# A change to a kernel

A Trainium2 kernel in Tile for eight cores. Each change is traced through the code before it is run; then its result is given, and at the end why.

## The reference

~~~python
import jax, jax.numpy as jnp
from jax import lax
import numpy as np
D_MODEL = 1024
BATCH = 1
SEQ = 512
DEPTH = 1
DEC_BATCH = 1
DEC_SEQ = 1024
PAST_LEN = 128
N_FOURIER_GROUPS = 4
FOURIER_GROUP_DIM = 128
FOURIER_WIDTH = N_FOURIER_GROUPS * FOURIER_GROUP_DIM
N_RET_HEADS = 8
RET_QK_DIM = 64
RET_V_DIM = 128
RET_QK_WIDTH = N_RET_HEADS * RET_QK_DIM
RET_V_WIDTH = N_RET_HEADS * RET_V_DIM
CHUNK = 128
ROPE_THETA = 10000.0
D_FF = 2816
CONV_WIDTH = 3
NORM_EPS = 1e-6
GN_EPS = 1e-5
IN_SPLITS = [FOURIER_WIDTH, RET_QK_WIDTH, RET_QK_WIDTH, RET_V_WIDTH, RET_V_WIDTH, D_MODEL, D_MODEL]
IN_WIDTH = sum(IN_SPLITS)
kernel_name = "hybrid_fnet_retention_convglu_encoder"
def rms_norm(x, g):
    xf = x.astype(jnp.float32)
    y = xf * lax.rsqrt(jnp.mean(xf * xf, axis=-1, keepdims=True) + NORM_EPS)
    return (y * g.astype(jnp.float32)).astype(x.dtype)
def rotary(x):
    s, d = x.shape[1], x.shape[-1]
    inv = ROPE_THETA ** (-jnp.arange(0, d, 2, dtype=jnp.float32) / d)
    ang = jnp.arange(s, dtype=jnp.float32)[:, None] * inv[None, :]
    cos = jnp.cos(ang)[None, :, None, :]
    sin = jnp.sin(ang)[None, :, None, :]
    xf = x.astype(jnp.float32)
    x1, x2 = xf[..., : d // 2], xf[..., d // 2:]
    return jnp.concatenate([x1 * cos - x2 * sin, x1 * sin + x2 * cos], axis=-1)
def fourier_mix(f):
    b, s, _ = f.shape
    fg = f.reshape(b, s, N_FOURIER_GROUPS, FOURIER_GROUP_DIM).astype(jnp.float32)
    y = jnp.fft.fft2(fg, axes=(1, 3), norm="ortho").real
    return y.reshape(b, s, FOURIER_WIDTH).astype(f.dtype)
def retention_direction(q, k, v, log_gamma, include_diag):
    b, s, h, dk = q.shape
    dv = v.shape[-1]
    n_chunks = s // CHUNK
    def chunks(t):
        return t.reshape(b, n_chunks, CHUNK, h, t.shape[-1]).transpose(1, 0, 3, 2, 4)
    qc, kc, vc = chunks(q), chunks(k), chunks(v)
    pos = jnp.arange(CHUNK, dtype=jnp.float32)
    diff = pos[:, None] - pos[None, :]
    mask = (diff >= 0) if include_diag else (diff > 0)
    inner_decay = jnp.where(mask[None], jnp.exp(log_gamma[:, None, None] * jnp.maximum(diff, 0.0)[None]), 0.0)
    q_decay = jnp.exp(log_gamma[:, None] * (pos + 1.0)[None])[..., None]
    k_decay = jnp.exp(log_gamma[:, None] * (CHUNK - 1.0 - pos)[None])[..., None]
    chunk_decay = jnp.exp(log_gamma * CHUNK)[:, None, None]
    def step(state, inp):
        qi, ki, vi = inp
        scores = jnp.einsum('bhqd,bhkd->bhqk', qi, ki) * inner_decay
        o = jnp.einsum('bhqk,bhke->bhqe', scores, vi) + jnp.einsum('bhqd,bhde->bhqe', qi * q_decay, state)
        state = chunk_decay * state + jnp.einsum('bhkd,bhke->bhde', ki * k_decay, vi)
        return state, o
    s0 = jnp.zeros((b, h, dk, dv), jnp.float32)
    _, o = lax.scan(step, s0, (qc, kc, vc))
    return o.transpose(1, 0, 3, 2, 4).reshape(b, s, h, dv)
def bidirectional_retention(q, k, v, g, decay_logit):
    b, s = q.shape[0], q.shape[1]
    log_gamma = jax.nn.log_sigmoid(decay_logit.astype(jnp.float32))
    qr = rotary(q) * (RET_QK_DIM ** -0.5)
    kr = rotary(k)
    vf = v.reshape(b, s, N_RET_HEADS, RET_V_DIM).astype(jnp.float32)
    o_fwd = retention_direction(qr, kr, vf, log_gamma[0], True)
    o_bwd = retention_direction(qr[:, ::-1], kr[:, ::-1], vf[:, ::-1], log_gamma[1], False)[:, ::-1]
    o = o_fwd + o_bwd
    mu = jnp.mean(o, axis=-1, keepdims=True)
    var = jnp.mean(jnp.square(o - mu), axis=-1, keepdims=True)
    o = (o - mu) * lax.rsqrt(var + GN_EPS)
    return o.reshape(b, s, RET_V_WIDTH).astype(v.dtype) * jax.nn.silu(g)
def encoder_layer(x, norm1_g, w_in, w_four_proj, w_ret_proj, w_out, ret_decay_logit,
                  norm2_g, w_up, conv_w, conv_b, w_down):
    b, s, _ = x.shape
    u = rms_norm(x, norm1_g)
    proj = u @ w_in
    f, q, k, v, g_ret, g_a, g_b = jnp.split(proj, list(np.cumsum(IN_SPLITS[:-1])), axis=-1)
    branch_a = fourier_mix(f) @ w_four_proj
    q = q.reshape(b, s, N_RET_HEADS, RET_QK_DIM)
    k = k.reshape(b, s, N_RET_HEADS, RET_QK_DIM)
    branch_b = bidirectional_retention(q, k, v, g_ret, ret_decay_logit) @ w_ret_proj
    merged = jax.nn.sigmoid(g_a) * branch_a + jax.nn.sigmoid(g_b) * branch_b
    x = x + merged @ w_out
    u2 = rms_norm(x, norm2_g)
    h_gate, h_val = jnp.split(u2 @ w_up, 2, axis=-1)
    hp = jnp.pad(h_gate, ((0, 0), (1, 1), (0, 0)))
    h_conv = hp[:, :-2] * conv_w[0] + hp[:, 1:-1] * conv_w[1] + hp[:, 2:] * conv_w[2] + conv_b
    x = x + (jax.nn.gelu(h_conv, approximate=False) * h_val) @ w_down
    return x
def setup_float32(seed: int = 0) -> dict:
    key = jax.random.key(0)
    ks = jax.random.split(key, 16)
    f32 = jnp.float32
    gamma0 = 1.0 - 2.0 ** (-5.0 - np.arange(N_RET_HEADS, dtype=np.float32))
    logit0 = jnp.asarray(np.log(gamma0 / (1.0 - gamma0)).astype(np.float32))
    decay_logit = logit0[None, None, :] + 0.05 * jax.random.normal(ks[7], (DEPTH, 2, N_RET_HEADS), f32)
    return {
        "x_prompt": jax.random.normal(ks[0], (BATCH, SEQ, D_MODEL), f32),
        "x_sample": jax.random.normal(ks[1], (DEC_BATCH, DEC_SEQ, D_MODEL), f32),
        "norm1_g": 1.0 + 0.02 * jax.random.normal(ks[2], (DEPTH, D_MODEL), f32),
        "w_in": jax.random.normal(ks[3], (DEPTH, D_MODEL, IN_WIDTH), f32) * D_MODEL ** -0.5,
        "w_four_proj": jax.random.normal(ks[4], (DEPTH, FOURIER_WIDTH, D_MODEL), f32) * FOURIER_WIDTH ** -0.5,
        "w_ret_proj": jax.random.normal(ks[5], (DEPTH, RET_V_WIDTH, D_MODEL), f32) * RET_V_WIDTH ** -0.5,
        "w_out": jax.random.normal(ks[6], (DEPTH, D_MODEL, D_MODEL), f32) * D_MODEL ** -0.5,
        "ret_decay_logit": decay_logit,
        "norm2_g": 1.0 + 0.02 * jax.random.normal(ks[8], (DEPTH, D_MODEL), f32),
        "w_up": jax.random.normal(ks[9], (DEPTH, D_MODEL, 2 * D_FF), f32) * D_MODEL ** -0.5,
        "conv_w": jax.random.normal(ks[10], (DEPTH, CONV_WIDTH, D_FF), f32) * CONV_WIDTH ** -0.5,
        "conv_b": 0.01 * jax.random.normal(ks[11], (DEPTH, D_FF), f32),
        "w_down": jax.random.normal(ks[12], (DEPTH, D_FF, D_MODEL), f32) * D_FF ** -0.5,
        "final_norm_g": 1.0 + 0.02 * jax.random.normal(ks[13], (D_MODEL,), f32),
    }
def reference_float32(x_prompt, x_sample, norm1_g, w_in, w_four_proj, w_ret_proj, w_out, ret_decay_logit,
              norm2_g, w_up, conv_w, conv_b, w_down, final_norm_g):
    def trunk(x):
        for l in range(DEPTH):
            x = encoder_layer(x, norm1_g[l], w_in[l], w_four_proj[l], w_ret_proj[l], w_out[l],
                              ret_decay_logit[l], norm2_g[l], w_up[l], conv_w[l], conv_b[l], w_down[l])
        return rms_norm(x, final_norm_g)
    y_prompt = trunk(x_prompt)
    y_sample = trunk(x_sample)
    return (y_prompt, y_sample)
_drawn_inputs = setup_float32
def setup_float32(seed=0):
    import zlib
    import numpy as np
    out = dict(_drawn_inputs(seed))
    spreads = {}
    factors = {'norm1_g': 3.409, 'norm2_g': 4.077, 'conv_b': 23.395, 'final_norm_g': 7.509}
    for name, (base, spread) in spreads.items():
        noise = np.random.default_rng([zlib.crc32(name.encode()), seed]).standard_normal(out[name].shape)
        drawn = base * np.exp(spread * noise) if base else spread * noise
        out[name] = __import__('jax').numpy.asarray(drawn.astype(out[name].dtype))
    for name, factor in factors.items():
        out[name] = (out[name] * factor).astype(out[name].dtype)
    return out
def setup_inputs():
    return {k: jnp.asarray(v).astype(jnp.bfloat16) for k, v in setup_float32(0).items()}
def reference(**inputs):
    out = reference_float32(**{k: v.astype(jnp.float32) for k, v in inputs.items()})
    return jax.tree.map(lambda v: v.astype(jnp.bfloat16), out)
~~~

## The kernel

This version passes the check below. Parts that the changes do not touch are left out, as marked.

~~~python
import math
import ml_dtypes
import numpy as np
import concourse.bass as bass
import concourse.tile as tile
from concourse import mybir
from concourse.libnrt import (
    PhysicalAddress,
    get_dma_mask_from_physical,
    logical_to_physical_core_id,
)
BF = mybir.dt.bfloat16
F32 = mybir.dt.float32
I32 = mybir.dt.int32
AF = mybir.ActivationFunctionType
OP = mybir.AluOpType
AX = mybir.AxisListType
NCOL = 1542
PB = 2
SB = 516
XN = 1584
XPB = 16
XSB = 544
def input_shard_spec():
    return {"ret_decay_logit": (None, None, ("core_a", "core_b", "hbm"))}
def _tables():
    t = {}
    inv = 10000.0 ** (-np.arange(0, 64, 2, dtype=np.float64) / 64)
    ang = np.arange(1024)[:, None] * inv[None, :]
    c, s = np.cos(ang), np.sin(ang)
    rope = np.concatenate([c, -s, s], axis=1)
    t["rope"] = rope.reshape(8, 128, 96).transpose(1, 0, 2).astype(ml_dtypes.bfloat16)
    a = 2 * np.pi * ((np.arange(256)[:, None] * np.arange(512)[None, :]) % 512) / 512
    tab = np.stack([np.cos(a), -np.sin(a)], 0).reshape(2, 2, 128, 512)
    t["fs"] = tab.transpose(2, 0, 1, 3).astype(ml_dtypes.bfloat16)
    p1 = 2 * np.pi * np.arange(512) / 1024
    p2 = 2 * np.pi * np.arange(256) / 512
    tw = np.concatenate(
        [np.cos(p1).reshape(4, 128), np.cos(p2).reshape(2, 128), np.sin(p1).reshape(4, 128), np.sin(p2).reshape(2, 128)], 0
    )
    t["tw"] = tw.T.astype(np.float32)
    a = 2 * np.pi * ((np.arange(128)[:, None] * np.arange(128)[None, :]) % 128) / 128
    cc, ss = np.cos(a) / math.sqrt(128), np.sin(a) / math.sqrt(128)
    t["ch"] = np.concatenate(
        [cc[:, 64:65], cc[:, 0:32], 0 * ss[:, 64:65], ss[:, 0:32], cc[:, 32:33], cc[:, 32:64], -ss[:, 32:33], ss[:, 32:64]], 1
    ).astype(ml_dtypes.bfloat16)
    j = np.arange(128)[:, None].astype(np.float64)
    i = np.arange(128)[None, :].astype(np.float64)
    eq = np.where(j < 64, i + 1, 128 - i)
    pos = np.concatenate([eq, np.maximum(i - j, 0), np.maximum(j - i, 0), 127 - j, j, t.pop("tw")], 1)
    t["pos"] = pos.astype(np.float32)
    t["pair4"] = (np.equal.outer(np.arange(128) % 32, np.arange(128) % 32) / 1024).astype(np.float32)
    t["pair"] = (np.equal.outer(np.arange(128) % 64, np.arange(128) % 64) / 1024).astype(np.float32)
    mk = np.zeros((128, 2, 2, 66))
    mk[np.arange(65), 0, 0, np.arange(1, 66)] = 1
    mk[127, 0, 1, 0] = 1
    mk[np.arange(63, 128), 1, 0, np.arange(65)] = 1
    mk[0, 1, 1, 65] = 1
    t["mk"] = mk.reshape(128, 264).astype(ml_dtypes.bfloat16)
    t["id"] = np.eye(128).astype(ml_dtypes.bfloat16)
    return t
def _a2a_masks(src_phys, dst_phys):
    taken = 0
    out = {}
    order = sorted(range(8), key=lambda r: bin(get_dma_mask_from_physical(src_phys, dst_phys[r])).count("1"))
    for r in order:
        free = get_dma_mask_from_physical(src_phys, dst_phys[r]) & ~taken
        es = [e for e in range(16) if free >> e & 1][:2]
        assert len(es) == 2
        m = sum(1 << e for e in es)
        taken |= m
        out[r] = m
    return out
def kernel(tc: tile.TileContext, ins: dict, outs: list) -> None:
    nc = tc.nc
    tabs = {k: nc.inline_tensor(v, name="tab_" + k) for k, v in _tables().items()}
    x_p, x_s = ins["x_prompt"], ins["x_sample"]
    w_in = ins["w_in"]
# ... lines 79 to 81 left out
    ):
        A1, A2, BB, CC = 0, 49920, 49920 + 90112, 49920 + 90112 + 49152
        cnt = [0]
        def at(off, shape, dt, name):
            return big.tile(shape, dt, name=name, offset=off)
        class Bump:
            def __init__(self, off, end):
                self.off, self.end = off, end
            def __call__(self, shape, dt, name):
                n = int(np.prod(shape[1:])) * mybir.dt.size(dt)
                n = (n + 31) // 32 * 32
                t = at(self.off, shape, dt, name)
                self.off += n
                assert self.off <= self.end, (name, self.off, self.end)
                return t
        def mm():
            cnt[0] += 1
            return ps.tile([128, 512], F32, name=f"mm{cnt[0]}", tag="mm", bufs=8)
        def tr():
            return mm()[:].bitcast(BF).rearrange("p (a b) -> p a b", b=128)
# ... lines 102 to 108 left out
        ta = c([128, 8, 196], BF, "ta")
        tb = c([128, 8, 196], BF, "tb")
        yrecv = c([128, 4, 196], BF, "yrecv")
        rrecv = c([128, 8, 196], BF, "rrecv")
# ... lines 113 to 128 left out
        wv = a([128, 8, 128], BF, "wv")
        qq = at(o_raw, [128, 12, 128], BF, "qq")
        zk = at(o_raw + 3072, [128, 12, 64], BF, "zk")
        o_t = a.off
        wfT = a([128, 8, 128], BF, "wfT")
        vrows = a([128, 128], BF, "vrows")
        vrows1 = a([128, 128], BF, "vrows1")
        chn = a([128, 66], BF, "chn")
        mk = a([128, 132], BF, "mk")
        kf0 = a([128, 12, 128], BF, "kf0")
        kb0 = a([128, 12, 128], BF, "kb0")
        wall = a([128, 8, 322], BF, "wall")
        fsT = a([128, 2, 2, 512], BF, "fsT")
        lhsC = a([128, 6, 128], BF, "lhsC")
        lhsS = a([128, 6, 128], BF, "lhsS")
        lc2 = a([128, 6, 128], BF, "lc2")
        ls2 = a([128, 6, 128], BF, "ls2")
        ftm = a([128, 3, 4, 66], BF, "ftm")
        rope = a([128, 8, 96], BF, "rope")
        rtmp = [a([128, 4, 128], BF, f"rtmp{i}") for i in range(4)]
        pos = a([128, 398], F32, "pos")
        tw = pos[:, 386:398]
        rob = a([128, 196], BF, "rob")
        dtm = a([128, 128], F32, "dtm")
        qdec = a([128, 128], BF, "qdec")
        dmat = a([128, 128], BF, "dmat")
        proj = a([128, 12, 322], BF, "proj")
        qkT = a([128, 3, 8, 128], BF, "qkT")
        qfbT = a([128, 12, 128], BF, "qfbT")
        sT = a([128, 12, 128], BF, "sT")
        S = a([128, 12, 128], F32, "S")
        Sb = a([128, 12, 128], BF, "Sb")
        o_osq = a.off
        osq = [a([128, 4, 128], BF, f"osq{i}") for i in range(2)]
        rtok = [a([128, 4, 128], BF, f"rtok{i}") for i in range(2)]
        ybuf = a([64, NCOL], BF, "ybuf")
        o_rbuf = a.off
        rbuf = a([128, NCOL], BF, "rbuf")
        wg = [at(BB + 8192 * i, [128, 8, 512], BF, f"wg{i}") for i in range(6)]
        wfour = at(A1 + 25344, [128, 4, 1024], BF, "wfour")
        wret = at(A1 + 25344 + 8192, [128, 8, 1024], BF, "wret")
        wout = at(A1, [128, 8, 1024], BF, "wout")
        sc = nc.scalar
        sy = nc.sync
        ve = nc.vector
        gp = nc.gpsimd
# ... lines 175 to 177 left out
        ve.memset(wz[:], 0.0)
        gp.dma_start(out=ident[:], in_=tabs["id"][:, :])
        gp.dma_start(out=vrows1[0:8, :], in_=ins["norm1_g"][0].rearrange("(k p) -> k p", p=128))
        gp.dma_start(out=lgb[:], in_=ins["ret_decay_logit"][0].rearrange("a b -> b a").to_broadcast([128, 2]))
        sy.dma_start_transpose(out=xT[:, :, XSB : XSB + 128], in_=x_s[0, 0:128, :])
        gp.memset(nexp[:], math.e)
        gp.memset(S[:, 0, :], 0.0)
# ... lines 185 to 196 left out
        def xload(i, n=2):
            src = x_s[0, 128 * i : 128 * (i + n), :] if i < 8 else x_p[0, 128 * (i - 8) : 128 * (i - 8 + n), :]
            sy.dma_start_transpose(out=xT[:, :, xoff[i] : xoff[i] + 128 * n], in_=src)
        pa_ = sc.partition_id()
        sc.dma_start(out=wqk[:, :, 0:64], in_=w_k[:, :, bass.ds(pa_ * 64 + 512, 64)])
        sc.dma_start(out=wqk[:, :, 64:128], in_=w_k[:, :, bass.ds(pa_ * 64 + 1024, 64)])
        sc.dma_start(out=wv[:], in_=w_k[:, :, bass.ds(pa_ * 128 + 1536, 128)])
        ps_ = sy.partition_id()
        sy.dma_start(out=chn[:], in_=tabs["ch"][:, bass.ds((ps_ % 2) * 66, 66)])
        xload(1, 1)
        sy.dma_start_transpose(
            out=wfT[:].rearrange("p k d -> p (k d)").unsqueeze(1), in_=w_in[0][:, bass.ds((ps_ // 2) * 128, 128)]
        )
        pid = ve.partition_id()
        xload(2, 1)
        xload(3, 1)
        sy.dma_start(out=pos[:], in_=tabs["pos"][:, :])
        xload(4)
        xload(6)
        sy.dma_start(out=rope[:], in_=tabs["rope"][:, :, :])
        xload(8)
        xload(10)
        sy.dma_start(out=mk[:], in_=tabs["mk"][:, bass.ds((ps_ % 2) * 132, 132)])
        def load_wg(i, eng=sy):
            c0 = 2560 + (512 * i + 1024) % 3072
            eng.dma_start(out=wg[i][:], in_=w_k[:, :, c0 : c0 + 512])
        load_wg(0)
        sy.dma_start(out=fsT[:], in_=tabs["fs"][:, :, :, :])
        load_wg(1)
        sy.dma_start(out=vrows[8:16, :], in_=ins["norm2_g"][0].rearrange("(k p) -> k p", p=128))
        sy.dma_start(out=vrows[16:82, :], in_=ins["conv_w"][0].flatten().rearrange("(k p) -> k p", p=128))
        sy.dma_start(out=vrows[82:104, :], in_=ins["conv_b"][0].rearrange("(k p) -> k p", p=128))
        load_wg(2)
        def load_k(w, nm, eng=sy, k0=0, k1=8):
            src = ins[nm][0].rearrange("(k p) n -> p k n", p=128)
            for k in range(k0, k1, 2):
                eng.dma_start(out=w[:, k : k + 2, :], in_=src[:, k : k + 2, :])
        def load_late():
            for i in (3, 4, 5):
                load_wg(i)
            src = ins["w_four_proj"][0].rearrange("(g c) n -> c g n", c=128)
            for p0, r0, n in ((0, 64, 1), (1, 0, 32), (33, 97, 31), (64, 96, 1), (65, 32, 32), (97, 65, 31)):
                sy.dma_start(out=wfour[p0 : p0 + n, :, :], in_=src[r0 : r0 + n, :, :])
            load_k(wret, "w_ret_proj", k1=2)
        def rsq(y, v, eps, eng=ve):
            n = y.shape[-1]
            eng.tensor_scalar(out=y, in0=v, scalar1=eps, scalar2=None, op0=OP.add)
            gp.tensor_tensor(out=y, in0=y, in1=nhalf[0 : y.shape[0], 0:n], op=OP.pow)
        g1 = vecs[:, 104:112]
        g2 = vecs[:, 8:16]
        lgx = small[:, 0:2]
        lab = small[:, 2:4]
        labs = small[:, 12:14]
        lg = small[:, 4:6]
        lgq = small[:, 6:7]
        kd = small[:, 7:9]
        g128 = small[:, 9:10]
        ln8 = vecs[:, 112:113]
        ve.memset(ln8, -math.log(8.0))
        def decay():
            ve.scalar_tensor_tensor(out=labs, in0=lgb[:], scalar=-1.0, in1=lgb[:], op0=OP.mult, op1=OP.min)
            ve.tensor_scalar(out=lgx, in0=lgb[:], scalar1=0.0, scalar2=None, op0=OP.min)
            gp.tensor_tensor(out=lab, in0=nexp[:], in1=labs, op=OP.pow)
            sc.activation(out=lab, in_=lab, func=AF.Ln, bias=1.0)
            gp.tensor_tensor(out=lg, in0=lgx, in1=lab, op=OP.subtract)
            gp.tensor_copy(out=lgq[0:64], in_=lg[0:64, 0:1])
            gp.tensor_copy(out=lgq[64:128], in_=lg[64:128, 1:2])
        def decay_tables():
            sc.activation(out=g128, in_=lgq, func=AF.Exp, scale=128.0)
            sc.activation(out=qdec[:], in_=pos[:, 0:128], func=AF.Exp, scale=lgq, bias=ln8)
            ve.tensor_scalar(out=dtm[:], in0=pos[:, 128:256], scalar1=lg[:, 0:1], scalar2=None, op0=OP.mult)
            ve.scalar_tensor_tensor(
                out=dtm[:], in0=pos[:, 256:384], scalar=lg[:, 1:2], in1=dtm[:], op0=OP.mult, op1=OP.add
            )
            sc.activation(out=dmat[:], in_=dtm[:], func=AF.Exp, bias=ln8)
            sc.activation(out=kd[:, 0:1], in_=pos[:, 384:385], func=AF.Exp, scale=lg[:, 0:1])
            sc.activation(out=kd[:, 1:2], in_=pos[:, 385:386], func=AF.Exp, scale=lg[:, 1:2])
        wps = mm()
        def warm(n):
            for _ in range(n):
                pe.matmul(wps[:], lhsT=ones[:], rhs=wz[:], start=True, stop=True)
        vmean = small[:, 16:24]
        wsc = at(o_osq + 1024, [128, 128], BF, "wsc")
        def wall_prep():
            vp = tr()
            pe.transpose(vp[:, 0, 0:8], vrows1[0:8, :], ident[0:8, 0:8])
            ve.tensor_copy(out=g1, in_=vp[:, 0, 0:8])
            gp.tensor_tensor(
                out=wall[:, 4:6, 66:194], in0=wqk[:, 4:6, :], in1=g1[:, 4:6].unsqueeze(2).to_broadcast([128, 2, 128]), op=OP.mult
            )
            for k in range(4):
                ve.tensor_scalar(out=wall[:, k, 66:194], in0=wqk[:, k, :], scalar1=g1[:, k : k + 1], scalar2=None, op0=OP.mult)
            for k in range(6, 8):
                sc.activation(out=wall[:, k, 66:194], in_=wqk[:, k, :], func=AF.Copy, scale=g1[:, k : k + 1])
        def wall_v():
            for k in range(5, 8):
                sc.activation(out=wsc[:], in_=wv[:, k, :], func=AF.Copy, accum_out=vmean[:, k : k + 1])
            ve.tensor_reduce(out=vmean[:, 0:5], in_=wv[:, 0:5, :], axis=AX.X, op=OP.add)
            ve.scalar_tensor_tensor(
                out=vmean[:, 0:5], in0=vmean[:, 0:5], scalar=-1.0 / 128, in1=g1[:, 0:5], op0=OP.mult, op1=OP.mult
            )
            for k in range(5):
                ve.tensor_scalar(
                    out=wall[:, k, 194:322], in0=wv[:, k, :], scalar1=g1[:, k : k + 1], scalar2=vmean[:, k : k + 1],
                    op0=OP.mult, op1=OP.add,
                )
                if k == 0:
                    ve.scalar_tensor_tensor(
                        out=vmean[:, 5:8], in0=vmean[:, 5:8], scalar=-1.0 / 128, in1=g1[:, 5:8], op0=OP.mult, op1=OP.mult
                    )
            for k in range(5, 8):
                sc.activation(
                    out=wall[:, k, 194:322], in_=wv[:, k, :], func=AF.Identity, scale=g1[:, k : k + 1], bias=vmean[:, k : k + 1]
                )
        def wall_f():
            wms = []
            for half in range(2):
                wm = mm()
                for k in range(4):
                    pe.matmul(wm[:, 66 * k : 66 * (k + 1)], lhsT=wfT[:, 4 * half + k, :], rhs=chn[:], start=True, stop=True)
                wms.append(wm)
            for half in range(2):
                ve.tensor_tensor(
                    out=wall[:, 4 * half : 4 * half + 4, 0:66],
                    in0=wms[half][:, 0:264].rearrange("p (k n) -> p k n", k=4),
                    in1=g1[:, 4 * half : 4 * half + 4].unsqueeze(2).to_broadcast([128, 4, 66]),
                    op=OP.mult,
                )
        def vecs_prep():
            vp = tr()
            pe.transpose(vp[:, 0, :], vrows[:], ident[:])
            ve.tensor_copy(out=vecs[:, 0:104], in_=vp[:, 0, 0:104])
# ... lines 329 to 333 left out
        def sqa(j, eng):
            o = xoff[2 * j]
            xs = xT[:, :, o : o + 256]
            if eng is sc:
                sc.activation(out=sq8[j % 3][:], in_=xs, func=AF.Square)
            else:
                eng.tensor_tensor(out=sq8[j % 3][:], in0=xs, in1=xs, op=OP.mult)
        def sqh(*js):
            for j in js:
                ve.tensor_tensor(out=sq4[j % 2][:], in0=sq8[j % 3][:, 0:4, :], in1=sq8[j % 3][:, 4:8, :], op=OP.add)
            for j in js:
                ve.tensor_tensor(out=sq2[j % 2][:], in0=sq4[j % 2][:, 0:2, :], in1=sq4[j % 2][:, 2:4, :], op=OP.add)
            for j in js:
                o = xoff[2 * j]
                ve.tensor_tensor(out=sqsum[:, o : o + 256], in0=sq2[j % 2][:, 0, :], in1=sq2[j % 2][:, 1, :], op=OP.add)
        def rst_mm(lo):
            q = mm()
            for t in range(lo, lo + 4):
                pe.matmul(q[:, t - lo : t - lo + 1], lhsT=sqsum[:, xoff[t] : xoff[t] + 128], rhs=mcol[:], start=True, stop=True)
            y = small[:, rcol[lo] : rcol[lo] + 4]
            ve.tensor_scalar(out=y, in0=q[:, 0:4], scalar1=1e-6, scalar2=None, op0=OP.add)
        def rst_pow(lo):
            y = small[:, rcol[lo] : rcol[lo] + 4]
            gp.tensor_tensor(out=y, in0=y, in1=nhalf[:], op=OP.pow)
        def rst(lo):
            rst_mm(lo)
            rst_pow(lo)
        pps = {}
        def pmm(t, ks=range(8), c0=0, c1=322):
            if t not in pps:
                pps[t] = mm()
            p = pps[t]
            for k in ks:
                pe.matmul(
                    p[:, c0:c1], lhsT=xT[:, k, xoff[t] : xoff[t] + 128], rhs=wall[:, k, c0:c1], start=k == 0, stop=k == 7
                )
        def pev(t):
            sc.activation(out=proj[:, t, :], in_=pps[t][:, 0:322], func=AF.Copy, scale=small[:, rcol[t] : rcol[t] + 1])
        rcnt = [0]
        def ropes(t0, c0):
# ... lines 374 to 377 left out
            def half(h):
                return lambda: ve.tensor_tensor(
                    out=b4[:, :, h::2, :], in0=src[:, :, 1 - h :: 2, :],
                    in1=rope[:, c0 : c0 + 4, 32 + 32 * h : 64 + 32 * h].unsqueeze(2).to_broadcast([128, 4, 2, 32]), op=OP.mult,
                )
            def add(o, lo, en):
                return lambda: en.tensor_tensor(out=o, in0=a_[:, :, lo : lo + 64], in1=b_[:, :, lo : lo + 64], op=OP.add)
            return [
                lambda: ve.tensor_tensor(
# ... lines 387 to 390 left out
                half(1),
                add(zk[:, t0 : t0 + 4, :], 64, ve),
                add(qq[:, t0 : t0 + 4, 0:64], 0, ve),
                add(qq[:, t0 : t0 + 4, 64:128], 0, gp),
            ]
        def run(fs):
            for f_ in fs:
                f_()
        def kfb(t0, en, which=None):
            for d in (0, 1) if which is None else (which,):
                o = (kf0, kb0)[d][:, t0 : t0 + 4, 64 * d : 64 * d + 64]
                en.tensor_scalar(out=o, in0=zk[:, t0 : t0 + 4, :], scalar1=kd[:, d : d + 1], scalar2=None, op0=OP.mult)
        def ret_tp(t0):
            p = tr()
            for i in range(4):
                pe.transpose(p[:, i, :], qq[:, t0 + i, :], ident[:])
            for i in range(2):
                pe.transpose(p[:, 4 + i, :], zk[:, t0 + 2 * i : t0 + 2 * i + 2, :].rearrange("p a b -> p (a b)"), ident[:])
            g = t0 // 4
            sc.activation(out=qkT[:, g, 0:6, :], in_=p[:, 0:6, :], func=AF.Copy)
        def ret_qfb(t0):
            ve.tensor_tensor(
                out=qfbT[:, t0 : t0 + 4, :], in0=qkT[:, t0 // 4, 0:4, :],
                in1=qdec[:].unsqueeze(1).to_broadcast([128, 4, 128]), op=OP.mult,
            )
# ... lines 416 to 430 left out
        def ret_kv(t0, n):
            kvs = kv_ps[t0] = []
            for g in range(n // 4):
                p = mm()
                for i in range(4):
                    t, u = t0 + 4 * g + i, t0 + n - 1 - (4 * g + i)
                    if 4 * g + i == n - 1:
                        break
                    sl = p[:, 128 * i : 128 * (i + 1)]
                    pe.matmul(sl[0:64], lhsT=kf0[:, t, 0:64], rhs=proj[:, t, 194:322], start=True, stop=True)
                    pe.matmul(sl[64:128], lhsT=kb0[:, u, 64:128], rhs=proj[:, u, 194:322], start=True, stop=True)
                kvs.append(p)
        def ret_state(t0, i):
            ve.scalar_tensor_tensor(
                out=S[:, t0 + i + 1, :], in0=S[:, t0 + i, :], scalar=g128,
                in1=kv_ps[t0][i // 4][:, 128 * (i % 4) : 128 * (i % 4 + 1)], op0=OP.mult, op1=OP.add,
            )
        def ret_sb(t0, n):
            ve.tensor_copy(out=Sb[0:64, t0 : t0 + n, :], in_=S[0:64, t0 : t0 + n, :])
            sc.activation(out=Sb[64:128, t0 : t0 + n, :], in_=S[64:128, t0 : t0 + n, :][:, ::-1, :], func=AF.Copy)
# ... lines 451 to 466 left out
        def ret_back(t0, u):
            p = tr()
            for i in range(4):
                pe.transpose(p[:, i, :], rtok[u][:, i, :], ident[:])
            sc.activation(
                out=rbuf[:, coff[t0] : coff[t0] + 512], in_=p[:, 0:4, :].rearrange("p t n -> p (t n)"), func=AF.Copy, scale=0.5
            )
        def fourier_pre(t0, n, l0, en):
# ... lines 475 to 480 left out
            def part(ap, c0):
                return ap[:, :, c0 + 2 : c0 + 33][:, :, ::-1]
            fs = []
            E = lambda **kw: fs.append(lambda: en.tensor_tensor(**kw))
            E(out=lc[:, :, 0:33], in0=f0[:, :, 0:33], in1=f1[:, :, 0:33], op=OP.add)
            E(out=lc[:, :, 33:64], in0=part(f0, 0), in1=part(f1, 0), op=OP.add)
            E(out=ls[:, :, 0:33], in0=f0[:, :, 33:66], in1=f1[:, :, 33:66], op=OP.add)
            fs.append(lambda: en.tensor_scalar(out=ls[:, :, 33:64], in0=ls[:, :, 2:33][:, :, ::-1], scalar1=-1.0, scalar2=None, op0=OP.mult))
            E(out=o, in0=f0, in1=f1, op=OP.subtract)
            E(out=m1, in0=o, in1=tw[:, l0 : l0 + h].unsqueeze(2).to_broadcast([128, h, 66]), op=OP.mult)
            E(out=m2, in0=o, in1=tw[:, 6 + l0 : 6 + l0 + h].unsqueeze(2).to_broadcast([128, h, 66]), op=OP.mult)
            E(out=lc[:, :, 64:97], in0=m1[:, :, 0:33], in1=m2[:, :, 33:66], op=OP.subtract)
            E(out=lc[:, :, 97:128], in0=part(m1, 0), in1=part(m2, 33), op=OP.add)
            E(out=ls[:, :, 64:97], in0=m2[:, :, 0:33], in1=m1[:, :, 33:66], op=OP.add)
            E(out=ls[:, :, 97:128], in0=part(m2, 0), in1=part(m1, 33), op=OP.subtract)
            for d_, s_ in ((lc2, lc), (ls2, ls)):
                E(out=d_[:, l0 : l0 + q, :], in0=s_[:, 0:q, :], in1=s_[:, q:h, :], op=OP.add)
                E(out=d_[:, l0 + q : l0 + h, :], in0=s_[:, 0:q, :], in1=s_[:, q:h, :], op=OP.subtract)
            return fs
        def fourier_mm(n, l0, s0):
# ... lines 501 to 503 left out
            N = 32 * n
# ... lines 505 to 514 left out
            for e in range(2):
# ... lines 516 to 518 left out
                )
        def tok_rstd(sq, y):
            q = mm()
            n = len(sq)
            for e, (lo, hi) in enumerate(((0, 128), (128, 196))):
                for k in range(n):
                    pe.matmul(q[0 : hi - lo, e : e + 1], lhsT=sq[k][:, lo:hi], rhs=mcol[:], start=k == 0, stop=k == n - 1)
            ve.tensor_scalar(out=y[:, 0:1], in0=q[:, 0:1], scalar1=1e-6, scalar2=None, op0=OP.add)
            ve.tensor_scalar(out=y[0:68, 1:2], in0=q[0:68, 1:2], scalar1=1e-6, scalar2=None, op0=OP.add)
            gp.tensor_tensor(out=y, in0=y, in1=nhalf[:, 0:2], op=OP.pow)
        def bcast(y, diag):
            ve.tensor_scalar(out=diag[:, 0:128], in0=ident[:], scalar1=y[:, 0:1], scalar2=None, op0=OP.mult)
            ve.tensor_scalar(out=diag[0:68, 128:196], in0=ident[0:68, 0:68], scalar1=y[0:68, 1:2], scalar2=None, op0=OP.mult)
            q = mm()
            pe.matmul(q[:, 0:128], lhsT=ones[:], rhs=diag[:, 0:128], start=True, stop=True)
            pe.matmul(q[:, 128:196], lhsT=ones[0:68, :], rhs=diag[0:68, 128:196], start=True, stop=True)
            return q
        WS, WP = slice(66, 196), slice(0, 66)
        own = small[:, 120:125]
        def own_xo_s():
            ve.tensor_copy(out=xo[:, :, WS], in_=xT[:, :, bass.ds(pid * 128 + XSB - 1, 130)])
            gp.tensor_tensor(out=uo[:, :, WS], in0=xo[:, :, WS], in1=g1.unsqueeze(2).to_broadcast([128, 8, 130]), op=OP.mult)
        def own_xo_p():
            ve.tensor_copy(out=xo[:, :, WP], in_=xT[:, :, bass.ds(pid * 64 + XPB - 1, 66)])
            gp.tensor_tensor(out=uo[:, :, WP], in0=xo[:, :, WP], in1=g1.unsqueeze(2).to_broadcast([128, 8, 66]), op=OP.mult)
        def own_bc(w):
            q = mm()
            pe.matmul(q[:, 0 : w.stop - w.start], lhsT=ones[:], rhs=dg[:, w], start=True, stop=True)
            sc.activation(out=rob[:, w], in_=q[:, 0 : w.stop - w.start], func=AF.Copy)
        def own_dg_s():
            ve.tensor_copy(out=own[:, 0:3], in_=rs_s[:, bass.ds(pid, 3)])
            for lo, hi, i, e in ((67, 195, 1, slice(0, 128)), (66, 67, 0, slice(127, 128)), (195, 196, 2, slice(0, 1))):
                ve.tensor_scalar(out=dg[:, lo:hi], in0=ident[:, e], scalar1=own[:, i : i + 1], scalar2=None, op0=OP.mult)
        def own_dg_p():
            ve.tensor_copy(out=own[:, 3:4], in_=rs_p[:, bass.ds(pid // 2 + 1, 1)])
            ve.tensor_copy(out=own[:, 4:5], in_=rs_p[:, bass.ds(pid // 2 + (pid % 2) * 2, 1)])
            ve.tensor_scalar(out=dg[:, WP], in0=mk[:, 0:66], scalar1=own[:, 3:4], scalar2=None, op0=OP.mult)
            ve.scalar_tensor_tensor(out=dg[:, WP], in0=mk[:, 66:132], scalar=own[:, 4:5], in1=dg[:, WP], op0=OP.mult, op1=OP.add)
        def own_uo(w):
            n = w.stop - w.start
            ve.tensor_tensor(out=uo[:, :, w], in0=uo[:, :, w], in1=rob[:, w].unsqueeze(1).to_broadcast([128, 8, n]), op=OP.mult)
        gps = {}
        def gate_mm(m, w, es=(0, 1)):
            p = gps.setdefault(m, None) or mm()
            gps[m] = p
            for e in es:
                mt = m + e
                for k in range(8):
                    pe.matmul(
                        p[:, 196 * e + w.start : 196 * e + w.stop],
                        lhsT=wg[mt // 4][:, k, 128 * (mt % 4) : 128 * (mt % 4 + 1)],
                        rhs=uo[:, k, w], start=k == 0, stop=k == 7,
                    )
        def gate(m, w=slice(0, 196), es=(0, 1)):
            gate_mm(m, w, es)
            p = gps[m]
            dst_t = (ta, tb, sgr)[m // 8]
            j = m % 8
            p3 = p[:, 0:392].rearrange("p (e n) -> p e n", e=2)
            sc.activation(out=dst_t[:, j : j + 2, :], in_=p3, func=AF.Tanh, scale=0.5)
            if m >= 16:
                ve.scalar_tensor_tensor(
                    out=sgr[:, j : j + 2, :], in0=sgr[:, j : j + 2, :], scalar=1.0, in1=p3, op0=OP.add, op1=OP.mult
                )
        ET = mybir.EngineType
        with tc.manual_schedule(engines={ET.PE, ET.DVE, ET.Activation, ET.Pool}):
            warm(8)
            decay()
            wall_prep()
            warm(4)
            pmm(0, c0=66, c1=194)
            wall_v()
            warm(5)
            pmm(1, c0=66, c1=194)
            wall_f()
            pmm(0, c0=194)
            pmm(1, c0=194)
            pmm(0, c1=66)
            pmm(1, c1=66)
            pmm(2)
            sqa(0, ve)
            sqh(0)
            sqa(1, sc)
            decay_tables()
            sqh(1)
            for z in (rs_s[:, 0:1], rs_s[:, 9:10], rs_p[:, 0:1], rs_p[:, 5:6]):
                gp.memset(z, 0.0)
            pmm(3)
            pmm(4)
            rst(0)
            sqa(2, sc)
            sqa(3, ve)
# ... lines 611 to 658 left out
            with tc.collective(replica_groups=[list(range(8))], shared_outs=[yrecv[:], rrecv[:]], sems=1) as cc:
# ... lines 660 to 674 left out
                ret_kv(8, 4)
                o0 = ret_out(0)
                for i in range(3):
                    ret_state(8, i)
                ret_sb(8, 4)
                o4 = ret_out(4)
                run(fourier_pre(8, 4, 4, ve)[7:])
                o0()
                gate(8)
                o8 = ret_out(8)
                o4()
                fourier_mm(8, 0, SB)
                gate(10)
                ret_back(0, 0)
                fourier_mm(4, 4, PB)
                ret_back(4, 1)
                gate_mm(12, slice(0, 196), (0,))
                o8()
                ret_back(8, 0)
                vecs_prep()
                load_k(wret, "w_ret_proj", sc, 2)
                gate(12, es=(1,))
                load_k(wout, "w_out", sc)
                for arm in tc.SwitchCoreId([mybir.EngineType.Pool], n=256):
                    h = arm.logical % 8
                    base = arm.logical - h
                    phys = [logical_to_physical_core_id(base + r, node_id_4=arm.node_id_4, trn_type="TRN2") for r in range(8)]
                    masks = _a2a_masks(arm.pa.phys, phys)
                    trs = []
                    for r in range(8):
                        pa = PhysicalAddress.from_phys(phys[r])
                        def dst(ap):
                            return bass.Dst(ap, rid=pa.rid, pnc=pa.pnc, write_sem=cc.sems[0].sem)
                        hp = 64 * (h % 2)
                        ps0, ss0 = PB - 1 + 64 * r, SB - 1 + 128 * r
                        trs.append(
                            bass.RemoteDMATransfer(
                                dma_engine_mask=masks[r],
                                pieces=[
                                    ([ybuf[:, ps0 : ps0 + 66]], [dst(yrecv[hp : hp + 64, h // 2, 0:66])]),
                                    ([ybuf[:, ss0 : ss0 + 130]], [dst(yrecv[hp : hp + 64, h // 2, 66:196])]),
                                    ([rbuf[:, ps0 : ps0 + 66]], [dst(rrecv[:, h, 0:66])]),
                                    ([rbuf[:, ss0 : ss0 + 130]], [dst(rrecv[:, h, 66:196])]),
                                ],
                                alu_op=bass.HOSTGEN_ALU_COPY,
                            )
                        )
                    cc.remote_dma_fused(trs)
                cc.wait_inc(cc.sems[0], 16, acquire=[yrecv[:], rrecv[:]], expected_ns=6000)
        with tc.manual_schedule(engines={ET.SP}):
            wu = []
            wu_k = ins["w_up"][0].rearrange("(k p) n -> p k n", p=128)
            for i in range(11):
                o = A2 + 8192 * ((i + (o_rbuf - A2) // 8192) % 11)
                g = at(o, [128, 8, 256], BF, f"wug{i}")
                v = at(o + 4096, [128, 8, 256], BF, f"wuv{i}")
                for t, c0 in ((g, 256 * i), (v, 2816 + 256 * i)):
                    for k in (0, 4):
                        sy.dma_start(out=t[:, k : k + 4, :], in_=wu_k[:, k : k + 4, c0 : c0 + 256])
                wu.append((g, v))
        for m in range(14, 24, 2):
            gate(m)
        for k in range(0, 8, 4):
            ve.tensor_tensor(out=rrecv[:, k : k + 4, :], in0=rrecv[:, k : k + 4, :], in1=sgr[:, k : k + 4, :], op=OP.mult)
        for m in range(8):
            p = mm()
            for k in range(4):
                pe.matmul(p[:, 0:196], lhsT=wfour[:, k, 128 * m : 128 * (m + 1)], rhs=yrecv[:, k, :], start=k == 0, stop=k == 3)
            for k in range(8):
                pe.matmul(p[:, 196:392], lhsT=wret[:, k, 128 * m : 128 * (m + 1)], rhs=rrecv[:, k, :], start=k == 0, stop=k == 7)
            ve.scalar_tensor_tensor(out=ta[:, m, :], in0=ta[:, m, :], scalar=1.0, in1=p[:, 0:196], op0=OP.add, op1=OP.mult)
            ve.scalar_tensor_tensor(out=tb[:, m, :], in0=tb[:, m, :], scalar=1.0, in1=p[:, 196:392], op0=OP.add, op1=OP.mult)
            ve.tensor_tensor(out=ta[:, m, :], in0=ta[:, m, :], in1=tb[:, m, :], op=OP.add)
        b = Bump(BB, BB + 49152)
        hT = b([128, 22, 194], BF, "hT")
        fing = b([128, 512], BF, "fing")
        pair = b([128, 128], F32, "pair")
        NB = (512, 256, 256, 256, 256)
        fing4 = b([128, 256], BF, "fing4")
        pair4 = b([128, 128], F32, "pair4")
        recv = [b([128, n // 128, 1024], BF, f"recv{i}") for i, n in enumerate(NB)]
        for rv in recv:
            gp.memset(rv[:], 0.0)
        epsc = b([128, 1], F32, "epsc")
        gp.memset(epsc[:], 1e-6)
        x2 = xo
        for m in range(8):
            p = mm()
            for k in range(8):
                pe.matmul(p[:, 0:196], lhsT=wout[:, k, 128 * m : 128 * (m + 1)], rhs=ta[:, k, :], start=k == 0, stop=k == 7)
            ve.scalar_tensor_tensor(out=x2[:, m, :], in0=p[:, 0:196], scalar=0.5, in1=xo[:, m, :], op0=OP.mult, op1=OP.add)
            sc.activation(out=uo[:, m, :], in_=x2[:, m, :], func=AF.Copy, scale=g2[:, m : m + 1])
            sc.activation(out=tb[:, m, :], in_=x2[:, m, :], func=AF.Square)
        wd = []
        wd_k = ins["w_down"][0].rearrange("(k p) n -> p k n", p=128)
        for i in range(11):
            d = at(A1 + 4096 * i, [128, 2, 1024], BF, f"wd{i}")
            wd.append(d)
        for i in range(11):
            sy.dma_start(out=wd[i][:], in_=wd_k[:, 2 * i : 2 * i + 2, :])
        fg = ins["final_norm_g"].rearrange("(h n) -> h n", h=2)
        for h in range(2):
            sy.dma_start(out=fing[64 * h : 64 * h + 64, :], in_=fg[h : h + 1, :].to_broadcast([64, 512]))
        sy.dma_start(out=pair[:], in_=tabs["pair"][:, :])
        sy.dma_start(out=pair4[:], in_=tabs["pair4"][:, :])
        fg = ins["final_norm_g"].rearrange("(h n) -> h n", h=4)
        for h in range(4):
            sy.dma_start(out=fing4[32 * h : 32 * h + 32, :], in_=fg[h : h + 1, :].to_broadcast([32, 256]))
        outb = [b([128, n], BF, f"outb{i}") for i, n in enumerate(NB)]
        zb = [b([128, 512], F32, f"zb{i}") for i in range(2)]
        fsq = b([128, 512], BF, "fsq")
        hgs = [b([128, 196], BF, f"hg{i}") for i in range(3)]
        hcs = [b([128, 194], BF, f"hc{i}") for i in range(3)]
        ges = [b([128, 194], BF, f"ge{i}") for i in range(3)]
        fsm = b([128, 32], F32, "fsm")
        r2b = b([128, 196], BF, "r2b")
        def up_mm(i):
            g, v = wu[i // 2]
            cs = slice(128 * (i % 2), 128 * (i % 2) + 128)
            p = mm()
            for k in range(8):
                pe.matmul(p[:, 0:196], lhsT=g[:, k, cs], rhs=uo[:, k, :], start=k == 0, stop=k == 7)
            for k in range(8):
                pe.matmul(p[:, 196:390], lhsT=v[:, k, cs], rhs=uo[:, k, 1:195], start=k == 0, stop=k == 7)
            return p[:, 0:196], p[:, 196:390]
        def up_post(i, pg, pv):
            hg, hc, ge = hgs[i % 3], hcs[i % 3], ges[i % 3]
            def cw(j):
                return vecs[:, 16 + 22 * j + i : 17 + 22 * j + i]
            ve.tensor_tensor(out=hg[:], in0=pg, in1=r2b[:], op=OP.mult)
            sc.activation(out=hc[:], in_=hg[:, 1:195], func=AF.Identity, scale=cw(1), bias=vecs[:, 82 + i : 83 + i])
            ve.scalar_tensor_tensor(out=hc[:], in0=hg[:, 0:194], scalar=cw(0), in1=hc[:], op0=OP.mult, op1=OP.add)
            ve.scalar_tensor_tensor(out=hc[:], in0=hg[:, 2:196], scalar=cw(2), in1=hc[:], op0=OP.mult, op1=OP.add)
            sc.activation(out=ge[:], in_=hc[:], func=AF.Gelu)
            gp.tensor_tensor(out=ge[:], in0=ge[:], in1=r2b[:, 1:195], op=OP.mult)
            ve.tensor_tensor(out=hT[:, i, :], in0=ge[:], in1=pv, op=OP.mult)
        first = []
        for i in range(2):
            for w in wu[0]:
                first.append((mm(), w, slice(128 * i, 128 * (i + 1))))
        for ks in (range(0, 6), range(6, 7), range(7, 8)):
            for p, w, cs in first:
                for k in ks:
                    pe.matmul(p[:, 0:196], lhsT=w[:, k, cs], rhs=uo[:, k, :], start=k == 0, stop=k == 7)
        f = [fsm[:, 24 + 2 * i : 26 + 2 * i] for i in range(4)]
        gp.memset(f[0], 1.0)
        tok_rstd([tb[:, k, :] for k in range(8)], f[0])
        p2 = up_mm(2)
        rq = bcast(f[0], dg)
        ve.tensor_copy(out=r2b[:], in_=rq[:, 0:196])
        up_post(0, first[0][0][:, 0:196], first[1][0][:, 1:195])
        up_post(1, first[2][0][:, 0:196], first[3][0][:, 1:195])
        up_post(2, *p2)
        for i in range(3, 22):
            up_post(i, *up_mm(i))
        blocks = [(64, 2, 0, 0, 0)] + [(32, 4, 66 + 32 * i, 1, 32 * i) for i in range(4)]
        dps = []
        def down_mm(bi, ks):
            T, G, h0, _, _ = blocks[bi]
            N = 1024 // G
            if ks[0] == 0:
                p = mm()
                dps.append(p)
                for m in range(N // 128):
                    for q in range(G):
                        pe.matmul(
                            p[T * q : T * q + T, 128 * m : 128 * (m + 1)],
# ... lines 842 to 851 left out
        def down_post(bi):
            T, G, h0, oi, row = blocks[bi]
            N = 1024 // G
            p = dps[bi]
            f = [fsm[:, 4 * bi + q : 4 * bi + q + 1] for q in range(3)]
            fg_, pair_ = (fing, pair) if G == 2 else (fing4, pair4)
            sc.activation(out=fsq[:, 0:N], in_=p[:, 0:N], func=AF.Square, accum_out=f[0])
            z = zb[bi % 2]
# ... lines 860 to 867 left out
            for arm in tc.SwitchCoreId([mybir.EngineType.Pool], n=256):
# ... lines 869 to 871 left out
                pa = PhysicalAddress.from_phys(phys[0])
                sem = gc.sems[5 if bi == 4 and r >= 4 else bi]
                pieces = []
                for q_ in range(G):
# ... lines 876 to 887 left out
                if r == 0:
                    tot = [bin(get_dma_mask_from_physical(q, phys[0])).count("1") for q in phys]
                    if bi == 4:
                        gc.wait_inc(gc.sems[4], sum(tot[0:4]), acquire=[rv[:, 0, :]])
                        gc.wait_inc(gc.sems[5], sum(tot[4:8]), acquire=[rv[:, 1, :]])
                    else:
                        gc.wait_inc(gc.sems[bi], sum(tot), acquire=[rv[:]])
            if G == 2:
                sy.dma_start(out=outs[oi][0].rearrange("(a p) c -> p a c", p=128), in_=rv[:])
            else:
                ov = outs[oi][0].rearrange("(a r t) c -> a r t c", a=2, r=4)
                for a_ in range(2):
                    sy.dma_start(out=ov[a_, :, row : row + T, :], in_=rv[:, a_, :])
        with tc.collective(replica_groups=[list(range(8))], shared_outs=[rv[:] for rv in recv], sems=6) as gc:
            ko = range(22)
# ... lines 903 to 912 left out
~~~

## The check

Each version is built for the chip and then run in the instruction-level simulator with its race detector on. The run must end, and the outputs must be finite and agree with the reference within bounds. A version can fail by a data race, a semaphore race, a deadlock, NaN or inf, wrong values, a read of memory that it has not written, or a refusal by the build. The simulator fills memory that was never written with NaN and refuses most reads of bytes that still belong to an earlier tile. Tile gives a tile its slot at its first write; tiles of one tag take their slots in the order in which the code first writes them, while other ready work may be reordered; a deadlock over slots is found when the kernel is built.

## Change 1, to the kernel above

~~~diff
--- before.py
+++ after.py
@@ -47,8 +47,8 @@
     j = np.arange(128)[:, None].astype(np.float64)
     i = np.arange(128)[None, :].astype(np.float64)
     eq = np.where(j < 64, i + 1, 128 - i)
-    pos = np.concatenate([eq, np.maximum(i - j, 0), np.maximum(j - i, 0), 127 - j, j, t.pop("tw")], 1)
-    t["pos"] = pos.astype(np.float32)
+    pos = np.concatenate([eq, np.maximum(i - j, 0), np.maximum(j - i, 0), 127 - j, j], 1)
+    t["pos"] = pos.astype(ml_dtypes.bfloat16)
     t["pair4"] = (np.equal.outer(np.arange(128) % 32, np.arange(128) % 32) / 1024).astype(np.float32)
     t["pair"] = (np.equal.outer(np.arange(128) % 64, np.arange(128) % 64) / 1024).astype(np.float32)
     mk = np.zeros((128, 2, 2, 66))
@@ -146,8 +146,8 @@
         ftm = a([128, 3, 4, 66], BF, "ftm")
         rope = a([128, 8, 96], BF, "rope")
         rtmp = [a([128, 4, 128], BF, f"rtmp{i}") for i in range(4)]
-        pos = a([128, 398], F32, "pos")
-        tw = pos[:, 386:398]
+        pos = a([128, 386], BF, "pos")
+        tw = a([128, 12], F32, "tw")
         rob = a([128, 196], BF, "rob")
         dtm = a([128, 128], F32, "dtm")
         qdec = a([128, 128], BF, "qdec")
@@ -216,6 +216,7 @@
         sy.dma_start(out=rope[:], in_=tabs["rope"][:, :, :])
         xload(8)
         xload(10)
+        sy.dma_start(out=tw[:], in_=tabs["tw"][:, :])
         sy.dma_start(out=mk[:], in_=tabs["mk"][:, bass.ds((ps_ % 2) * 132, 132)])
         def load_wg(i, eng=sy):
             c0 = 2560 + (512 * i + 1024) % 3072
@@ -258,6 +259,7 @@
             ve.tensor_scalar(out=lgx, in0=lgb[:], scalar1=0.0, scalar2=None, op0=OP.min)
             gp.tensor_tensor(out=lab, in0=nexp[:], in1=labs, op=OP.pow)
             sc.activation(out=lab, in_=lab, func=AF.Ln, bias=1.0)
+        def decay_b():
             gp.tensor_tensor(out=lg, in0=lgx, in1=lab, op=OP.subtract)
             gp.tensor_copy(out=lgq[0:64], in_=lg[0:64, 0:1])
             gp.tensor_copy(out=lgq[64:128], in_=lg[64:128, 1:2])
@@ -292,19 +294,13 @@
             for k in range(5, 8):
                 sc.activation(out=wsc[:], in_=wv[:, k, :], func=AF.Copy, accum_out=vmean[:, k : k + 1])
             ve.tensor_reduce(out=vmean[:, 0:5], in_=wv[:, 0:5, :], axis=AX.X, op=OP.add)
-            ve.scalar_tensor_tensor(
-                out=vmean[:, 0:5], in0=vmean[:, 0:5], scalar=-1.0 / 128, in1=g1[:, 0:5], op0=OP.mult, op1=OP.mult
-            )
-            for k in range(5):
-                ve.tensor_scalar(
+            ve.scalar_tensor_tensor(out=vmean, in0=vmean, scalar=-1.0 / 128, in1=g1, op0=OP.mult, op1=OP.mult)
+            for k in range(6):
+                (gp if k == 5 else ve).tensor_scalar(
                     out=wall[:, k, 194:322], in0=wv[:, k, :], scalar1=g1[:, k : k + 1], scalar2=vmean[:, k : k + 1],
                     op0=OP.mult, op1=OP.add,
                 )
-                if k == 0:
-                    ve.scalar_tensor_tensor(
-                        out=vmean[:, 5:8], in0=vmean[:, 5:8], scalar=-1.0 / 128, in1=g1[:, 5:8], op0=OP.mult, op1=OP.mult
-                    )
-            for k in range(5, 8):
+            for k in range(6, 8):
                 sc.activation(
                     out=wall[:, k, 194:322], in_=wv[:, k, :], func=AF.Identity, scale=g1[:, k : k + 1], bias=vmean[:, k : k + 1]
                 )
@@ -587,6 +583,7 @@
             wall_prep()
             warm(4)
             pmm(0, c0=66, c1=194)
+            decay_b()
             wall_v()
             warm(5)
             pmm(1, c0=66, c1=194)
@@ -692,9 +689,7 @@
                 o8()
                 ret_back(8, 0)
                 vecs_prep()
-                load_k(wret, "w_ret_proj", sc, 2)
                 gate(12, es=(1,))
-                load_k(wout, "w_out", sc)
                 for arm in tc.SwitchCoreId([mybir.EngineType.Pool], n=256):
                     h = arm.logical % 8
                     base = arm.logical - h
@@ -720,6 +715,10 @@
                             )
                         )
                     cc.remote_dma_fused(trs)
+                gp.memset(wret[:, 2:8, 0:1], 0.0)
+                gp.memset(wout[:, :, 0:1], 0.0)
+                load_k(wret, "w_ret_proj", k0=2)
+                load_k(wout, "w_out")
                 cc.wait_inc(cc.sems[0], 16, acquire=[yrecv[:], rrecv[:]], expected_ns=6000)
         with tc.manual_schedule(engines={ET.SP}):
             wu = []
@@ -765,6 +764,9 @@
             ve.scalar_tensor_tensor(out=x2[:, m, :], in0=p[:, 0:196], scalar=0.5, in1=xo[:, m, :], op0=OP.mult, op1=OP.add)
             sc.activation(out=uo[:, m, :], in_=x2[:, m, :], func=AF.Copy, scale=g2[:, m : m + 1])
             sc.activation(out=tb[:, m, :], in_=x2[:, m, :], func=AF.Square)
+            for lv in (1, 2, 4):
+                if (m + 1) % (2 * lv) == 0:
+                    ve.tensor_tensor(out=tb[:, m, :], in0=tb[:, m - lv, :], in1=tb[:, m, :], op=OP.add)
         wd = []
         wd_k = ins["w_down"][0].rearrange("(k p) n -> p k n", p=128)
         for i in range(11):
@@ -818,7 +820,7 @@
                     pe.matmul(p[:, 0:196], lhsT=w[:, k, cs], rhs=uo[:, k, :], start=k == 0, stop=k == 7)
         f = [fsm[:, 24 + 2 * i : 26 + 2 * i] for i in range(4)]
         gp.memset(f[0], 1.0)
-        tok_rstd([tb[:, k, :] for k in range(8)], f[0])
+        tok_rstd([tb[:, 7, :]], f[0])
         p2 = up_mm(2)
         rq = bcast(f[0], dg)
         ve.tensor_copy(out=r2b[:], in_=rq[:, 0:196])
~~~

### Trace

1. The diff, in order.
- `_tables`: `t["pos"]` becomes [128,386] bf16 and `t["tw"]` is no longer popped.
- Tiles: `pos` is bf16 [128,386]; `tw` is its own F32 [128,12] tile, and every later `a(...)` offset moves.
- A new SP load fills `tw`.
- `decay` is cut in two: `decay_b` holds `lg` and `lgq`, and is called after `pmm(0, c0=66, c1=194)`.
- `wall_v`: one multiply over all of `vmean`; the k=5 row moves to Pool; ACT keeps k=6,7.
- The ACT loads of `wret[:, 2:8]` and `wout` are removed. Two Pool memsets and SP loads appear after `cc.remote_dma_fused(trs)`.
- `tb` gets a pairwise sum on DVE, and `tok_rstd` receives only `tb[:, 7, :]`.

2. Table contents. The columns are 128+128+128+1+1 = 386, which matches the tile. Does bf16 lose anything? `eq` is 1..128, the two maxima are 0..127, and `127 - j` and `j` are 0..127. All are integers with at most 8 significant bits, so they are exact. The sines and cosines, which would lose bits, are now in `tw`. `t["tw"] = tw.T.astype(np.float32)` has 4+2+4+2 = 12 columns by 128 rows, giving [128,12]. The comprehension over `_tables().items()` creates `tabs["tw"]`, and the DMA moves F32 to F32 with no cast, which an SP queue requires.

3. Readers of `pos` and `tw`. `sc.activation(out=qdec[:], in_=pos[:, 0:128]...)`, the two `dtm` operations and the two `kd` activations read bf16. `pos[:, 385:386]` starts on a 2-byte boundary, which is enough for a bf16 element. `dtm` stays F32. `tw[:, l0 : l0 + h]` and `tw[:, 6 + l0 : 6 + l0 + h]` reach at most column 12. `tw` is written by `sy.dma_start(out=tw[:], ...)`, traced before every `fourier_pre`, so the reader gets a dependency on that DMA.

4. Offsets. The old `pos` took 1592 bytes, padded to 1600. The new pair takes 772 padded to 800, plus 48 padded to 64: 864. Everything behind shrinks by 736 bytes, a multiple of 32, so space only gets easier. `wsc` sits at `o_osq + 1024`, still exactly `osq[1]`, because `o_osq` moves with it. `(o_rbuf - A2) // 8192` may drop by one; its start is in left-out lines. Could that make `wug`/`wuv` overlap one another? Modulo 11 the blocks are still a permutation of 11 blocks of 8192 = 90112 bytes, ending at BB. Only which old tiles each load must outlast changes, and these are tracked per tile.

5. Decay. Pool now runs the `lab` power, the `wall[:, 4:6, 66:194]` multiply, then `lg = lgx - lab` and two `lgq` copies. ACT runs Ln after the power, then the k=6,7 scales. Is `lg` or `lgq` read before `decay_b`? The direct reader is `decay_tables()`, called after `sqa(1, sc)`, and `kfb` reads its `kd`; both come later. Cycle check: Pool's multiply needs `g1`, which comes from PE and DVE, and neither needs `lg`. No loop. The `lgq` copies read the partitions they write, behind Tile's semaphores.

6. `wall_v`. ACT accumulates `vmean[:, 5:8]` for k=5,6,7; DVE reduces `vmean[:, 0:5]`. The new multiply reads all 8 columns with `g1` = `vecs[:, 104:112]`, also 8 wide. It touches ACT's three columns, so DVE waits for ACT's third accumulation. ACT waits there only for `wv`, and the preceding scales only for `g1`, written earlier on DVE. No cycle. Coverage of `wall[:, k, 194:322]`: k=0..4 DVE, 5 Pool, 6 and 7 ACT; each once. Pool's operands are all SBUF, and its scalars `g1[:, 5:6]` and `vmean[:, 5:6]` are [128,1] slices from the same tiles as DVE's. Both were final before the Pool row starts. `pmm(0, c0=194)` reads all eight rows and depends on three engines. The negative mean is computed exactly as before for every column.

7. Weight loads. Who writes each row of `wret`? `load_k(wret, "w_ret_proj", k1=2)` in `load_late` writes k=0,1; the new call with `k0=2` writes 2, 4 and 6 in pairs. `wout` gets k=0,2,4,6 pairs. The memsets cover column 0 of `wret` k=2..7 and of `wout` k=0..7, so each DMA piece overlaps a memset and is a write-after-write behind it. The zeros are replaced before `pe.matmul(p[:, 196:392], lhsT=wret...)` and the `wout` matmuls, which depend on the DMAs. Pool memset to SBUF is legal.

8. Old tenants. `wout` spans bytes 0..16384 and `wret` 33536..49920. `xT` is 8·1584·2 = 25344 bytes, matching the start of `wfour`, so `wout` probably lies on it. Its readers (`pmm`, `sqa`, `own_xo_*`) belong before the old ACT load, which was traced earlier than the new memset. Moving the first write later cannot add an earlier-tenant reader behind it. The release then gates the memset, and the memset gates the DMA.

9. Hang? Pool reaches the memsets after the fused send. SP's `wout` loads wait for Pool; does anything before the send wait for those loads? Their readers are after the collective. Pool's `cc.wait_inc(cc.sems[0], 16, ...)` needs the eight cores' sends, each issued before that core's memsets. SP's `wu` loads wait for `rbuf` and other A2 tiles, released by the send or by their last compute readers and not by `wout`. Either order on SP finishes. The semaphore count is unchanged, and no transpose is added beside remote writes. The `wd` loads reuse A1 after `wout`'s readers, as traced.

10. `tb` tree by hand.
- m=0: none.
- m=1: tb1 = t0+t1.
- m=3: tb3 = t2+t3, then tb3 = tb1+tb3, four terms.
- m=5: tb5 = t4+t5, and 6%4 stops it.
- m=7: tb7 = t6+t7, then +tb5, then +tb3, eight terms.
ACT writes `tb[:, m, :]` before DVE reads it, and in-place output over `in1` is elementwise. The previous readers of `tb` (`ta + tb`) are on DVE, ahead of ACT's overwrite by dependency.

11. `tok_rstd` with n=1: `start` and `stop` are both true for k=0, once each for columns 0 and 1. The second start clears bits, not column 0's data, and column 0 takes no more accumulation. Is three-level bf16 rounding too coarse? Each add errs by at most about 2^-8, averaged over 128 partitions and halved by the power -0.5; far below bf16 output noise. It is elementwise addition, not an accumulating reduce.

12. Weighing. No printed line leaves a reader without a writer, an unordered pair or a cycle. The riskiest new access is the late SP write into `wout` over old A1 bytes, closed by `gp.memset(wout[:, :, 0:1], 0.0)`, which takes the slot first and orders each DMA piece. Residual doubt lies in the left-out tenants of A1. The forecast is a pass.

Verdict before the run: it passes the check (chance of passing: 87 in 100).

### Result

The version passed the check.

## Why change 1 passed

A near version produced NaN or inf:

~~~text
concourse.bass_interp.WorkerFailure: Worker process crashed during simulation: 1 (exit code 1), 2 (exit code 1), 3 (exit code 1), 4 (exit code 1), 5 (exit code 1), 6 (exit code 1), 7 (exit code 1), 8 (exit code 1)
Worker 1 raised bass_rust.NonfiniteError: tab_pos has 16 nan elements, 0.03048780487804878%
(The other workers' errors are in this exception's `raised`, and on stderr.)
~~~

From that version to this one:

~~~diff
--- before.py
+++ after.py
@@ -48,7 +48,6 @@
     i = np.arange(128)[None, :].astype(np.float64)
     eq = np.where(j < 64, i + 1, 128 - i)
-    pos = np.concatenate([eq, np.maximum(i - j, 0), np.maximum(j - i, 0), 127 - j, j], 1).astype(ml_dtypes.bfloat16)
-    raw = np.ascontiguousarray(t.pop("tw").astype(np.float32)).view(ml_dtypes.bfloat16)
-    t["pos"] = np.concatenate([pos, raw], 1)
+    pos = np.concatenate([eq, np.maximum(i - j, 0), np.maximum(j - i, 0), 127 - j, j], 1)
+    t["pos"] = pos.astype(ml_dtypes.bfloat16)
     t["pair4"] = (np.equal.outer(np.arange(128) % 32, np.arange(128) % 32) / 1024).astype(np.float32)
     t["pair"] = (np.equal.outer(np.arange(128) % 64, np.arange(128) % 64) / 1024).astype(np.float32)
@@ -148,6 +147,6 @@
         rope = a([128, 8, 96], BF, "rope")
         rtmp = [a([128, 4, 128], BF, f"rtmp{i}") for i in range(4)]
-        pos = a([128, 410], BF, "pos")
-        tw = pos[:, 386:410].bitcast(F32)
+        pos = a([128, 386], BF, "pos")
+        tw = a([128, 12], F32, "tw")
         rob = a([128, 196], BF, "rob")
         dtm = a([128, 128], F32, "dtm")
@@ -218,4 +217,5 @@
         xload(8)
         xload(10)
+        sy.dma_start(out=tw[:], in_=tabs["tw"][:, :])
         sy.dma_start(out=mk[:], in_=tabs["mk"][:, bass.ds((ps_ % 2) * 132, 132)])
         def load_wg(i, eng=sy):
~~~

The easiest place to break was the dtype under which the twiddle table is held. The near version stored the float32 sines and cosines as raw halves, `.view(ml_dtypes.bfloat16)`, inside `t["pos"]`, and read them back through `pos[:, 386:410].bitcast(F32)`. The low half of a float32 is arbitrary mantissa bits. Read as bf16, it is NaN when its eight exponent bits are all ones and its fraction is not zero.

The message names `tab_pos` with 16 NaN elements. The table has 128 × 410 = 52480 elements, and 16 of these is the printed 0.0305 %. The first 386 columns are integers from 0 to 128, so the NaNs can only lie in the 24 raw columns. The deciding rule: the simulator tests the source that a DMA load reads, in the dtype of the view through which it is read. The load `sy.dma_start(out=pos[:], in_=tabs["pos"][:, :])` reads the table without a bitcast, so as bf16, whatever dtype a later reader uses.

Here `t["tw"] = tw.T.astype(np.float32)` stays in the dictionary, `tw = a([128, 12], F32, "tw")` receives it as float32, and `pos` holds only exact small integers. No element of either table is non-finite. A plain copy with a later bitcast would likely keep the bits on a chip (not run).

The trace in hindsight. The forecast was right. Step 2 decided it: integers up to 128 are exact in bf16, and `tw` travels as float32. It did not ask whether packed float bits would pass a finiteness check, so the near version's fault went unnamed.

Step 9 is false in "Pool's `cc.wait_inc(cc.sems[0], 16, ...)`" needing "the eight cores' sends": the call only declares the count and holds no engine; this core's later accesses to `yrecv` and `rrecv` wait. Step 4's "still exactly `osq[1]`" holds for the start address only: `wsc` takes 256 bytes and `osq[1]` takes 1024. Step 6's "the preceding scales only for `g1`" leaves out that they also read `wqk`, and that they follow on ACT the Ln that waits for Pool's power. Neither closes a cycle.

The recounted numbers of steps 2, 4, 8 and 10 agree: 12 columns, 736 bytes, `wret` at 33536 to 49920, eight terms. Step 8 guessed that `xT` lies under `wout`; its placement is left out. The pass settles the doubt about old A1 tenants for the simulator.

To carry over. When a change packs float32 data into a bf16 table as raw bits, check whether any half-word is NaN or inf in the dtype of each view that reads it, the load's included: the simulator checks the load's source so, and a load without a bitcast reads bf16 even if every later reader bitcasts back.
